# A change to a kernel

A Trainium2 kernel in Tile for eight cores. Each change is traced through the code before it is run; then its result is given, and at the end why.

## The reference

~~~python
import jax, jax.numpy as jnp
from jax import lax
import numpy as np
D_MODEL = 1024
BATCH = 1
SEQ = 256
DEPTH = 1
CHUNK = 64
N_META = 16
POOL_WIDTH = 512
POOL_WINDOWS = (2, 4, 8, 16)
POOL_GROUPS = len(POOL_WINDOWS)
POOL_GROUP_DIM = POOL_WIDTH // POOL_GROUPS
POOL_OUT_DIM = D_MODEL // POOL_GROUPS
CONV_WIDTH = 512
CONV_KERNEL = 31
N_BRANCHES = 2
IN_COLS = POOL_WIDTH + 2 * CONV_WIDTH + N_BRANCHES * D_MODEL
N_EXPERTS = 32
TOP_K = 4
D_EXPERT = D_MODEL
SWIGLU_LIMIT = 7.0
SWIGLU_ALPHA = 1.702
MOE_BLOCK = 256
RMS_EPS = 1e-5
LN_EPS = 1e-5
kernel_name = "hybrid_pool_conformerconv_moe_block"
def rmsnorm(x, g):
    xf = x.astype(jnp.float32)
    y = xf * lax.rsqrt(jnp.mean(xf * xf, axis=-1, keepdims=True) + RMS_EPS)
    return (y * g.astype(jnp.float32)).astype(x.dtype)
def pool_mixer(u, w_grp, scale):
    b, l, _ = u.shape
    uf = u.astype(jnp.float32)
    cs = jnp.cumsum(uf, axis=1)
    t = jnp.arange(1, l + 1, dtype=jnp.float32)[None, :, None]
    outs = []
    for g, w in enumerate(POOL_WINDOWS):
        c = cs[..., g * POOL_GROUP_DIM:(g + 1) * POOL_GROUP_DIM]
        c_prev = jnp.pad(c, ((0, 0), (w, 0), (0, 0)))[:, :l]
        mean = (c - c_prev) / jnp.minimum(t, float(w))
        outs.append(mean - uf[..., g * POOL_GROUP_DIM:(g + 1) * POOL_GROUP_DIM])
    d = jnp.stack(outs, axis=2).astype(u.dtype)
    y = jnp.einsum('blgc,gcd->blgd', d, w_grp).reshape(b, l, D_MODEL)
    return y * scale
def conformer_conv(v, gt, k_dw, b_dw, ln_g, ln_b, w_pw2, b_pw2):
    a = v * jax.nn.sigmoid(gt)
    c = lax.conv_general_dilated(
        a, k_dw[:, None, :], window_strides=(1,),
        padding=[(CONV_KERNEL - 1, 0)],
        dimension_numbers=('NWC', 'WIO', 'NWC'),
        feature_group_count=CONV_WIDTH) + b_dw
    cf = c.astype(jnp.float32)
    mu = jnp.mean(cf, axis=-1, keepdims=True)
    var = jnp.mean(jnp.square(cf - mu), axis=-1, keepdims=True)
    cn = ((cf - mu) * lax.rsqrt(var + LN_EPS) * ln_g.astype(jnp.float32)
          + ln_b.astype(jnp.float32)).astype(v.dtype)
    return jax.nn.silu(cn) @ w_pw2 + b_pw2
def moe_ffn(h, router_w, router_b, w_gu, b_gu, w_dn, b_dn):
    n_tok = h.shape[0]
    logits = h.astype(jnp.float32) @ router_w.astype(jnp.float32) + router_b.astype(jnp.float32)
    top_v, top_i = lax.top_k(logits, TOP_K)
    gates = jax.nn.softmax(top_v, axis=-1)
    n_assign = n_tok * TOP_K
    e_flat = top_i.reshape(-1)
    tok_flat = jnp.arange(n_assign, dtype=jnp.int32) // TOP_K
    g_flat = gates.reshape(-1)
    order = jnp.argsort(e_flat)
    se, stok, sg = e_flat[order], tok_flat[order], g_flat[order]
    counts = jnp.bincount(e_flat, length=N_EXPERTS)
    padded = (counts + MOE_BLOCK - 1) // MOE_BLOCK * MOE_BLOCK
    start = jnp.cumsum(counts) - counts
    pend = jnp.cumsum(padded)
    pstart = pend - padded
    dest = pstart[se] + jnp.arange(n_assign, dtype=jnp.int32) - start[se]
    n_blocks = -(-n_assign // MOE_BLOCK) + N_EXPERTS
    n_slots = n_blocks * MOE_BLOCK
    slot_tok = jnp.zeros((n_slots,), jnp.int32).at[dest].set(stok)
    slot_g = jnp.zeros((n_slots,), jnp.float32).at[dest].set(sg)
    block_e = jnp.minimum(
        jnp.searchsorted(pend, jnp.arange(n_blocks, dtype=pend.dtype) * MOE_BLOCK, side='right'),
        N_EXPERTS - 1)
    def expert_block(args):
        idx, gw, e = args
        xb = h[idx]
        gu = xb @ w_gu[e] + b_gu[e]
        gate, up = gu[:, :D_EXPERT], gu[:, D_EXPERT:]
        gate = jnp.minimum(gate, SWIGLU_LIMIT)
        up = jnp.clip(up, -SWIGLU_LIMIT, SWIGLU_LIMIT)
        act = (up + 1.0) * (gate * jax.nn.sigmoid(gate * SWIGLU_ALPHA))
        y = act @ w_dn[e] + b_dn[e]
        return y * gw[:, None].astype(y.dtype)
    y = lax.map(expert_block, (slot_tok.reshape(n_blocks, MOE_BLOCK),
                               slot_g.reshape(n_blocks, MOE_BLOCK), block_e))
    return jax.ops.segment_sum(y.reshape(n_slots, D_MODEL), slot_tok, num_segments=n_tok)
def setup_float32(seed: int = 0) -> dict:
    key = jax.random.key(0)
    ks = jax.random.split(key, 24)
    f32 = jnp.float32
    n = lambda k, s, sc: jax.random.normal(k, s, f32) * sc
    L_ = DEPTH
    return {
        "x": n(ks[0], (BATCH, SEQ, D_MODEL), 1.0),
        "meta_tokens": n(ks[1], (N_META, D_MODEL), 1.0),
        "norm_mix_g": 1.0 + n(ks[2], (L_, D_MODEL), 0.05),
        "w_in": n(ks[3], (L_, D_MODEL, IN_COLS), D_MODEL ** -0.5),
        "b_in": n(ks[4], (L_, IN_COLS), 0.02),
        "w_pool_grp": n(ks[5], (L_, POOL_GROUPS, POOL_GROUP_DIM, POOL_OUT_DIM), POOL_GROUP_DIM ** -0.5),
        "pool_scale": 1.0 + n(ks[6], (L_, D_MODEL), 0.1),
        "w_dwconv": n(ks[7], (L_, CONV_KERNEL, CONV_WIDTH), CONV_KERNEL ** -0.5),
        "b_dwconv": n(ks[8], (L_, CONV_WIDTH), 0.02),
        "conv_ln_g": 1.0 + n(ks[9], (L_, CONV_WIDTH), 0.05),
        "conv_ln_b": n(ks[10], (L_, CONV_WIDTH), 0.02),
        "w_pw2": n(ks[11], (L_, CONV_WIDTH, D_MODEL), CONV_WIDTH ** -0.5),
        "b_pw2": n(ks[12], (L_, D_MODEL), 0.02),
        "w_out": n(ks[13], (L_, D_MODEL, D_MODEL), D_MODEL ** -0.5),
        "norm_ffn_g": 1.0 + n(ks[14], (L_, D_MODEL), 0.05),
        "router_w": n(ks[15], (L_, D_MODEL, N_EXPERTS), D_MODEL ** -0.5),
        "router_b": n(ks[16], (L_, N_EXPERTS), 0.01),
        "w_gate_up": n(ks[17], (L_, N_EXPERTS, D_MODEL, 2 * D_EXPERT), D_MODEL ** -0.5),
        "b_gate_up": n(ks[18], (L_, N_EXPERTS, 2 * D_EXPERT), 0.02),
        "w_down": n(ks[19], (L_, N_EXPERTS, D_EXPERT, D_MODEL), D_EXPERT ** -0.5),
        "b_down": n(ks[20], (L_, N_EXPERTS, D_MODEL), 0.02),
        "norm_final_g": 1.0 + n(ks[21], (D_MODEL,), 0.05),
    }
def reference_float32(x, meta_tokens, norm_mix_g, w_in, b_in, w_pool_grp, pool_scale,
              w_dwconv, b_dwconv, conv_ln_g, conv_ln_b, w_pw2, b_pw2, w_out,
              norm_ffn_g, router_w, router_b, w_gate_up, b_gate_up, w_down, b_down,
              norm_final_g):
    bsz, seq, d = x.shape
    meta = jnp.broadcast_to(meta_tokens[None].astype(x.dtype), (bsz, N_META, d))
    h = jnp.concatenate([meta, x], axis=1)
    length = seq + N_META
    c0 = POOL_WIDTH
    c1 = c0 + CONV_WIDTH
    c2 = c1 + CONV_WIDTH
    c3 = c2 + D_MODEL
    for l in range(DEPTH):
        xn = rmsnorm(h, norm_mix_g[l])
        proj = xn @ w_in[l] + b_in[l]
        u = proj[..., :c0]
        v = proj[..., c0:c1]
        gt = proj[..., c1:c2]
        g_a = proj[..., c2:c3]
        g_b = proj[..., c3:]
        y_a = pool_mixer(u, w_pool_grp[l], pool_scale[l])
        y_b = conformer_conv(v, gt, w_dwconv[l], b_dwconv[l], conv_ln_g[l], conv_ln_b[l],
                             w_pw2[l], b_pw2[l])
        mixed = jax.nn.sigmoid(g_a) * y_a + jax.nn.sigmoid(g_b) * y_b
        h = h + mixed @ w_out[l]
        hn = rmsnorm(h, norm_ffn_g[l]).reshape(bsz * length, d)
        h = h + moe_ffn(hn, router_w[l], router_b[l], w_gate_up[l], b_gate_up[l],
                        w_down[l], b_down[l]).reshape(bsz, length, d)
    h = rmsnorm(h, norm_final_g)
    return h[:, N_META:]
_drawn_inputs = setup_float32
def setup_float32(seed=0):
    import zlib
    import numpy as np
    out = dict(_drawn_inputs(seed))
    spreads = {}
    factors = {'b_gate_up': 5.768, 'b_down': 6.568}
    for name, (base, spread) in spreads.items():
        noise = np.random.default_rng([zlib.crc32(name.encode()), seed]).standard_normal(out[name].shape)
        drawn = base * np.exp(spread * noise) if base else spread * noise
        out[name] = __import__('jax').numpy.asarray(drawn.astype(out[name].dtype))
    for name, factor in factors.items():
        out[name] = (out[name] * factor).astype(out[name].dtype)
    return out
def setup_inputs():
    return {k: jnp.asarray(v).astype(jnp.bfloat16) for k, v in setup_float32(0).items()}
def reference(**inputs):
    out = reference_float32(**{k: v.astype(jnp.float32) for k, v in inputs.items()})
    return jax.tree.map(lambda v: v.astype(jnp.bfloat16), out)
~~~

## The kernel

This version passes the check below. Parts that the changes do not touch are left out, as marked.

~~~python
import concourse.bass as bass
from concourse import mybir
BF = mybir.dt.bfloat16
F32 = mybir.dt.float32
HF = mybir.dt.float16
ALU = mybir.AluOpType
ACT = mybir.ActivationFunctionType
AX = mybir.AxisListType
C8 = ("core_a", "core_b", "hbm")
RG = [list(range(8))]
D = 1024
NM = 16
L = 272
NE = 4
CAP = 64
EPS = 1e-5
def input_shard_spec():
    return {
        "w_pool_grp": (None, ("core_a", "core_b"), None, "hbm"),
        "pool_scale": (None, C8),
        "w_dwconv": (None, None, C8),
        "b_dwconv": (None, C8),
# ... lines 23 to 30 left out
def kernel(tc, ins, outs):
    nc = tc.nc
    out = outs[0]
    def sync_dep(later, earlier, why):
        tc.add_manual_dep(
            later.ins, earlier.ins.name,
            mybir.DependencyInfo(mybir.DependencyClass.Sync, mybir.DependencyReason.DATA),
            reason=why)
    def after(later, earlier):
        tc.add_manual_dep(
            later.ins, earlier.ins.name,
            mybir.DependencyInfo(mybir.DependencyClass.NoSync, mybir.DependencyReason.DATA),
            reason="issue order")
    import contextlib
    with contextlib.ExitStack() as st:
        cst = st.enter_context(tc.tile_pool(name="cst", bufs=1))
        wp = st.enter_context(tc.tile_pool(name="wp", bufs=2))
        wpc = st.enter_context(tc.tile_pool(name="wpc", bufs=1))
        est = contextlib.ExitStack()
        sb = est.enter_context(tc.tile_pool(name="sb", bufs=1))
        c_all = cst.tile([128, 8, 128], HF, name="c_all")
        recv1 = cst.tile([128, 2048], HF, name="recv1")
        hn_all = cst.tile([128, 8, 256], HF, name="hn_all")
        g_all = cst.tile([128, 2, 32], F32, name="g_all")
        recv2 = cst.tile([128, 2048], HF, name="recv2")
        o_all = cst.tile([128, 8, 130], F32, name="o_all")
        ones = cst.tile([128, 128], BF, name="ones")
        nc.vector.memset(ones[:], 1.0)
        ident = cst.tile([128, 128], BF, name="ident")
        nc.gpsimd.affine_select(ident[:], ones[:], pattern=[[-1, 128]], base=0, channel_multiplier=1,
                                compare_op=ALU.is_equal, fill=0.0)
        identh = cst.tile([128, 128], HF, name="identh")
        nc.vector.tensor_copy(identh[:], ident[:])
        tri = cst.tile([128, 128], BF, name="tri")
        nc.gpsimd.affine_select(tri[:], ones[:], pattern=[[1, 128]], base=0, channel_multiplier=-1,
                                compare_op=ALU.is_gt, fill=0.0)
        iota1 = cst.tile([128, CAP], F32, name="iota1")
        nc.gpsimd.iota(iota1[:], pattern=[[1, CAP]], base=1, channel_multiplier=0,
                       allow_small_or_imprecise_dtypes=True)
        nhalf = cst.tile([128, 4], F32, name="nhalf")
        nc.vector.memset(nhalf[:], -0.5)
        eps1 = cst.tile([128, 1], F32, name="eps1")
        nc.vector.memset(eps1[:], EPS)
        warm = cst.tile([128, 4], F32, name="warm")
# ... lines 75 to 78 left out
        prev = []
        def paced(n, **kw):
            i_ = nc.sync.dma_start(**kw)
            if len(prev) >= 3:
                sync_dep(i_, prev[-3], "pace")
            prev.extend([i_] * n)
        def load_gu(e, pool, ks=range(8), pairs=0):
            if len(gu_t) == e:
                gu_t.append([])
            for k in ks:
                if k % 2 == 0:
                    t_ = pool.tile([128, 2, 2048], BF, name=f"gu{k}", tag=f"gu{k}")
                    gu_t[e] += [t_[:, 0], t_[:, 1]]
                    if k < pairs:
                        paced(2, out=t_[:], in_=wgu[0, e, k * 128:(k + 2) * 128, :].rearrange("(a p) n -> p a n", p=128))
                if k >= pairs:
                    paced(1, out=gu_t[e][k], in_=wgu[0, e, k * 128:(k + 1) * 128, :])
        def load_dn(e, pool, pairs=False):
            d_l = []
            if pairs:
                for k in range(2):
                    t_ = pool.tile([128, 2, 2, 1024], BF, name=f"dnp{k}", tag=f"dnp{k}")
# ... lines 101 to 105 left out
            for k in range(4):
                t_ = pool.tile([128, 2048], BF, name=f"dn{k}", tag=f"dn{k}")
# ... lines 108 to 117 left out
        xt = [sb.tile([128, D], BF, name=f"x{i}") for i in range(2)]
        xm = sb.tile([NM, D], BF, name="xm", tag="xm")
        w_in = sb.tile([128, 8, 512], BF, name="w_in")
        wi = ins["w_in"][0].rearrange("(k p) n -> p k n", p=128)
        rows = sb.tile([64, 128], BF, name="rows")
        b5 = sb.tile([1, 512], BF, name="b5")
# ... lines 124 to 147 left out
        bdw = sb.tile([1, 64], BF, name="bdw")
        nc.gpsimd.dma_start(out=bdw[:], in_=ins["b_dwconv"][:, :])
        w_pool = sb.tile([128, 128], BF, name="w_pool")
# ... lines 151 to 156 left out
        sel = cst.tile([128, 2, 32], HF, name="sel")
# ... lines 158 to 162 left out
        identf = cst.tile([128, 128], F32, name="identf")
        nc.vector.tensor_copy(identf[:], ident[:])
        m4 = cst.tile([128, 128], F32, name="m4")
        id32 = cst.tile([128, 32], F32, name="id32")
# ... lines 167 to 169 left out
        ident2 = cst.tile([128, 64], BF, name="ident2")
        nc.vector.tensor_tensor(ident2[:], ident[:, 0:64], ident[:, 64:128], op=ALU.add)
        ptab = cst.tile([128, 8, 4], F32, name="ptab")
# ... lines 173 to 175 left out
        pcoef = cst.tile([128, 4], F32, name="pcoef")
        vpid = nc.vector.partition_id()
        selx = cst.tile([128, 2, 32], BF, name="selx")
# ... lines 179 to 182 left out
        with tc.collective(replica_groups=RG, shared_outs=[c_all[:], recv1[:], hn_all[:], g_all[:], recv2[:], o_all[:]],
                           sems=9) as cc:
            s_c, s_r1, s_hn, s_g, s_f0, s_f2, s_f3, s_o, s_o3 = cc.sems
            with tc.psum_pool(name="psA", bufs=8) as pp:
                def bank(dt=F32):
                    n = 512 if dt == F32 else 1024
                    return pp.tile([128, n], dt, name="bank", tag="bank")
                pr_ps = bank(BF)
                nc.tensor.transpose(pr_ps[:, 0:64], rows[:], ident[0:64, 0:64])
                cols = cst.tile([128, 64], F32, name="cols")
# ... lines 193 to 195 left out
                onel = sb.tile([1, L], BF, name="onel")
                nc.vector.memset(onel[:], 1.0)
                ss = sb.tile([128, 3], F32, name="ss")
                nc.vector.memset(ss[:], 1.0)
                junk = sb.tile([128, D], BF, name="junk", tag="tA0")
                junk2 = sb.tile([128, D], BF, name="junk2", tag="tA1")
# ... lines 202 to 204 left out
                junk3 = sb.tile([NM, D], BF, name="junk3", tag="tC")
                nc.scalar.activation(junk3[:], xm[:], ACT.Square, accum_out=ss[0:NM, 2:3])
                rs = sb.tile([128, 3], F32, name="rs")
                nc.vector.tensor_scalar(rs[:], ss[:], 1.0 / D, EPS, op0=ALU.mult, op1=ALU.add)
                pow_i = nc.gpsimd.tensor_tensor(rs[:], rs[:], nhalf[:, 0:3], op=ALU.pow)
                wdiag = sb.tile([128, 16, 64], BF, name="wdiag")
# ... lines 211 to 213 left out
                after(wd_i, pow_i)
                def pool_dma(**kw):
                    after(nc.gpsimd.dma_start(**kw), wd_i)
                w_pw2 = sb.tile([128, 4, 128], BF, name="w_pw2")
                pool_dma(out=w_pw2[:], in_=ins["w_pw2"][0].rearrange("(p k) n -> p k n", k=4))
                lnr = sb.tile([1, 1024], BF, name="lnr")
                gfr = sb.tile([1, 1024], BF, name="gfr", tag="xm")
# ... lines 221 to 223 left out
                w_out = sb.tile([128, D], BF, name="w_out")
                pool_dma(out=w_out[:], in_=ins["w_out"][0])
                rw = sb.tile([128, 8, 32], BF, name="rw")
                pool_dma(out=rw[:], in_=ins["router_w"][0].rearrange("(p k) n -> p k n", k=8))
                rb = sb.tile([1, 32], BF, name="rb")
                pool_dma(out=rb[:], in_=ins["router_b"][:, :])
                bgu = cst.tile([9, NE, 2, 128], BF, name="bgu")
# ... lines 231 to 233 left out
                bdn = cst.tile([NE, D], BF, name="bdn")
                pool_dma(out=bdn[:], in_=ins["b_down"][0])
                gfin = sb.tile([4, 256], BF, name="gfin")
                pool_dma(out=gfin[:], in_=ins["norm_final_g"].rearrange("(q f) -> q f", q=4))
                e8 = cst.tile([9, 8, 64], BF, name="e8")
# ... lines 239 to 241 left out
                q4 = cst.tile([4, 4, 32], BF, name="q4")
# ... lines 243 to 246 left out
                xs = [sb.tile([128, D], HF, name=f"xs{i}", tag=f"tA{i}") for i in range(2)]
                xsm = sb.tile([NM, D], HF, name="xsm", tag="tC")
# ... lines 249 to 251 left out
                xT = sb.tile([128, 8, L], HF, name="xT", tag="tD")
                for k in range(8):
# ... lines 254 to 260 left out
                    else:
                        nc.vector.tensor_scalar(xT[:, k, :], tp[:, 0:L], g_mix(k), None, op0=ALU.mult)
                def proj(c0, t0):
                    ps = bank()
                    nc.tensor.matmul(ps[:, 0:L - t0], b5[:, c0:c0 + 128], onel[:, t0:L], start=True, stop=False)
                    for k in range(8):
                        nc.tensor.matmul(ps[:, 0:L - t0], w_in[:, k, c0:c0 + 128], xT[:, k, t0:L],
                                         start=False, stop=k == 7)
                    return ps
                ps_vg = proj(128, 0)
                a2 = sb.tile([128, 288], HF, name="a2")
                nc.vector.memset(a2[:], 0.0)
                sg = sb.tile([128, L], F32, name="sg", tag="sg")
                nc.scalar.activation(sg[0:64, :], ps_vg[64:128, 0:L], ACT.Sigmoid)
                nc.vector.tensor_tensor(a2[0:64, 14:14 + L], ps_vg[0:64, 0:L], sg[0:64, :], op=ALU.mult)
                nc.scalar.copy(a2[64:128, 13:13 + L], a2[0:64, 14:14 + L])
                ps_u = proj(0, 0)
                c_ps = bank()
                for t in range(2):
                    o_ = c_ps[:, t * 64:(t + 1) * 64]
                    nc.tensor.matmul(o_, ones[0:1, :], bdw[:], start=True, stop=False)
                    for pr in range(16):
                        k0 = 2 * pr + t * 128
                        nc.tensor.matmul(o_, a2[:, k0:k0 + 128], wdiag[:, pr, :], start=False, stop=pr == 15)
                c_sb = sb.tile([128, 128], HF, name="c_sb")
                nc.scalar.copy(c_sb[:], c_ps[:, 0:128])
                inc = cc.remote_dma_broadcast_einops(c_all[:], c_sb[:], remote_sem=s_c, repeat="R p f -> S p R f")
                cc.wait_inc(s_c, inc, acquire=[c_all[:]])
                rw32 = sb.tile([128, 8, 32], F32, name="rw32")
# ... lines 290 to 292 left out
                sga = sb.tile([128, 256], F32, name="sga")
                sgb = sb.tile([128, 256], F32, name="sgb")
                nc.scalar.activation(sga[:], ps_ga[:, 0:256], ACT.Sigmoid)
                nc.scalar.activation(sgb[:], ps_gb[:, 0:256], ACT.Sigmoid)
                u = sb.tile([128, L], F32, name="u", tag="u")
                nc.vector.tensor_copy(u[:], ps_u[:, 0:L])
                win = [u]
                for i, w in enumerate((1, 2, 4, 8)):
                    s_ = sb.tile([128, L], F32, name=f"win{i}", tag="win", bufs=3)
                    lo = 2 * w - 1
                    nc.vector.tensor_tensor(s_[:, lo:L], win[-1][:, lo:L], win[-1][:, lo - w:L - w], op=ALU.add)
                    win.append(s_)
                dacc = u
                for g in range(4):
                    n_ = sb.tile([128, 256], HF if g == 3 else F32, name=f"dacc{g}", tag="dacc", bufs=2)
                    nc.vector.scalar_tensor_tensor(out=n_[:], in0=win[g + 1][:, NM:L], scalar=pcoef[:, g:g + 1],
                                                   in1=u[:, NM:L] if g == 0 else dacc[:], op0=ALU.mult,
                                                   op1=ALU.subtract if g == 0 else ALU.add)
                    dacc = n_
                ya_ps = bank()
                nc.tensor.matmul(ya_ps[:, 0:256], w_pool[:], dacc[:], start=True, stop=True)
                m1 = sb.tile([128, 256], F32, name="m1")
                nc.vector.scalar_tensor_tensor(out=m1[:], in0=ya_ps[:, 0:256], scalar=cols[:, 16:17], in1=sga[:],
                                               op0=ALU.mult, op1=ALU.mult)
                ln_ps = bank()
                for k in range(16):
                    src = lnr[:, 0:512] if k < 4 else lnr[:, 512:1024] if k < 8 else gfr[:]
                    m = 4 if k < 8 else 8
                    nc.tensor.matmul(ln_ps[:, k:k + 1], src.rearrange("o (c k) -> o k c", k=m)[:, k % m, :], ones[0:1, 0:1],
                                     start=True, stop=True, skip_group_check=True)
                lnf = sb.tile([128, 16], F32, name="lnf")
                nc.scalar.copy(lnf[:], ln_ps[:, 0:16])
                st6 = sb.tile([128, 2, 6], F32, name="st6")
                mv = sb.tile([128, 2, 2], F32, name="mv")
                cn = sb.tile([128, 2, 512], HF, name="cn", tag="tA0")
                lrs = sb.tile([128, 2], F32, name="lrs")
                cview = c_all[:].rearrange("p r (t c) -> p t r c", t=2)
                ccop = sb.tile([128, 2, 512], HF, name="ccop", tag="tA1")
# ... lines 331 to 336 left out
                for t in range(2):
                    nc.vector.tensor_scalar(cn[:, t, :], ccop[:, t, :], mv[:, t, 0:1], lrs[:, t:t + 1],
                                            op0=ALU.subtract, op1=ALU.mult)
                sl = sb.tile([128, 4, 256], HF, name="sl", tag="tC")
                yb_ps = bank()
                for k in range(4):
                    tp = bank(HF)
                    for t in range(2):
                        nc.tensor.transpose(tp[:, t * 128:(t + 1) * 128], cn[:, t, :].rearrange("p (c k) -> p k c", k=4)[:, k, :], identh[:])
                    nc.scalar.activation(sl[:, k, :], tp[:, 0:256], ACT.Silu, scale=lnf[:, k:k + 1], bias=lnf[:, 4 + k:5 + k])
                    nc.tensor.matmul(yb_ps[:, 0:256], w_pw2[:, k, :], sl[:, k, :], start=k == 0, stop=k == 3)
                m2 = sb.tile([128, 256], F32, name="m2", tag="sg")
                nc.vector.scalar_tensor_tensor(out=m2[:], in0=yb_ps[:, 0:256], scalar=cols[:, 17:18], in1=sgb[:],
                                               op0=ALU.add, op1=ALU.mult)
                mixed = sb.tile([128, 256], HF, name="mixed")
                nc.vector.tensor_tensor(mixed[:], m1[:], m2[:], op=ALU.add)
                part1 = sb.tile([128, 2048], HF, name="part1", tag="tD")
# ... lines 354 to 368 left out
                gfb = cst.tile([128, 256], F32, name="gfb")
                nc.scalar.copy(gfb[:], gf_ps[:, 0:256])
                rb_ps = bank()
                nc.tensor.matmul(rb_ps[0:32, 0:32], ones[0:1, 0:32], rb[:], start=True, stop=True)
                rbb = sb.tile([32, 32], F32, name="rbb")
# ... lines 374 to 376 left out
                for t in range(2):
                    for q in range(4):
                        nc.tensor.matmul(hq_ps[q * 32:(q + 1) * 32, 0:256], selx[:, t, :], xt[t][:, q * 256:(q + 1) * 256],
                                         start=t == 0, stop=False, tile_position=(0, q * 32), skip_group_check=True)
                for t in range(2):
                    for k in range(8):
                        nc.tensor.matmul(hT_ps[:, k * 32:(k + 1) * 32],
                                         xt[t][:].rearrange("r (c k) -> r k c", k=8)[:, k, :], selx[:, t, :],
                                         start=t == 0 and k == 0, stop=False, skip_group_check=True)
                for t in range(2):
                    for q in range(4):
                        nc.tensor.matmul(hq_ps[q * 32:(q + 1) * 32, 0:256], sel[:, t, :],
                                         recv1[:, t * 1024 + q * 256:t * 1024 + (q + 1) * 256],
                                         start=False, stop=t == 1, tile_position=(0, q * 32), skip_group_check=True)
                for t in range(2):
                    for k in range(8):
                        nc.tensor.matmul(hT_ps[:, k * 32:(k + 1) * 32],
                                         recv1[:, t * 1024:(t + 1) * 1024].rearrange("r (c k) -> r k c", k=8)[:, k, :],
                                         sel[:, t, :],
                                         start=False, stop=t == 1, skip_group_check=True)
                hq = cst.tile([128, 256], F32, name="hq")
                nc.vector.tensor_copy(hq[:], hq_ps[:, 0:256])
                ssq = sb.tile([128, 1], F32, name="ssq")
                hjunk = sb.tile([128, 256], BF, name="hjunk")
                nc.scalar.activation(hjunk[:], hq_ps[:, 0:256], ACT.Square, accum_out=ssq[:])
                hgT = sb.tile([128, 8, 32], F32, name="hgT", tag="u")
                nc.vector.tensor_tensor(hgT[:], hT_ps[:, 0:256].rearrange("p (k t) -> p k t", k=8),
                                        lnf[:, 8:16].unsqueeze(2).to_broadcast([128, 8, 32]), op=ALU.mult)
                sm_ps = bank()
                nc.tensor.matmul(sm_ps[:, 0:1], m4[:], ssq[:], start=True, stop=True)
                hrs = sb.tile([128, 1], F32, name="hrs")
                nc.vector.tensor_scalar(hrs[:], sm_ps[:, 0:1], 1.0 / D, EPS, op0=ALU.mult, op1=ALU.add)
                nc.gpsimd.tensor_tensor(hrs[:], hrs[:], nhalf[:, 0:1], op=ALU.pow)
                hnq = sb.tile([128, 256], HF, name="hnq")
                nc.vector.tensor_scalar(hnq[:], hq[:], hrs[:], None, op0=ALU.mult)
                inc = cc.remote_dma_broadcast_einops(hn_all[:], hnq[:], remote_sem=s_hn,
                                                     repeat="R (i j) f -> S (R j) i f", sizes={"j": 16})
# ... lines 414 to 417 left out
                lg = sb.tile([32, 32], F32, name="lg")
                nc.vector.scalar_tensor_tensor(out=lg[:], in0=lg_ps[0:32, 0:32], scalar=hrs[0:32, :], in1=rbb[:],
                                               op0=ALU.mult, op1=ALU.add)
                m8 = sb.tile([32, 8], F32, name="m8")
                nc.vector.max(out=m8[:], in_=lg[:])
                nm = sb.tile([32, 1], F32, name="nm")
                nc.vector.tensor_scalar(nm[:], m8[:, 0:1], -1.0, None, op0=ALU.mult)
                ex = sb.tile([32, 32], F32, name="ex")
                nc.scalar.activation(ex[:], lg[:], ACT.Exp, bias=nm[:])
                exm = sb.tile([32, 32], F32, name="exm")
                es = sb.tile([32, 1], F32, name="es")
                nc.vector.scalar_tensor_tensor(out=exm[:], in0=lg[:], scalar=m8[:, 3:4], in1=ex[:], op0=ALU.is_ge,
                                               op1=ALU.mult, accum_out=es[:])
                nc.vector.reciprocal(es[:], es[:])
                gt = sb.tile([32, 32], F32, name="gt")
                nc.vector.tensor_scalar(gt[:], exm[:], es[:], None, op0=ALU.mult)
                inc = cc.remote_dma_broadcast_einops(g_all[:], gt[:], remote_sem=s_g,
                                                     repeat="R (t j) e -> S (R j) t e", sizes={"j": 16})
                cc.wait_inc(s_g, inc, acquire=[g_all[:]])
            est.close()
            wp3 = st.enter_context(tc.tile_pool(name="wp3", bufs=1, reuse_waits="tile"))
            lt = st.enter_context(tc.tile_pool(name="lt", bufs=1, reuse_waits="tile"))
# ... lines 440 to 442 left out
            with tc.psum_pool(name="acc", bufs=1) as pacc, tc.psum_pool(name="pf", bufs=1) as pf, \
                    tc.psum_pool(name="psB", bufs=3) as pp:
                def bank(dt=F32):
                    n = 512 if dt == F32 else 1024
                    return pp.tile([128, n], dt, name="bankB", tag="bankB")
                g4 = lt.tile([128, 2, 4], F32, name="g4")
                nc.vector.tensor_copy(g4[:], g_all[:, :, bass.ds(vpid * 4, 4)])
                g4b = lt.tile([128, 2, 4], BF, name="g4b")
                nc.vector.tensor_copy(g4b[:], g4[:])
                mk = lt.tile([128, 2, 4], BF, name="mk")
                nc.vector.tensor_scalar(mk[:], g4[:], 0.0, None, op0=ALU.is_gt)
                rk_ps = bank()
                nc.tensor.matmul(rk_ps[:, 0:4], tri[:], mk[:, 0, :], start=True, stop=True)
                nc.tensor.matmul(rk_ps[:, 4:8], tri[:], mk[:, 1, :], start=True, stop=False)
                nc.tensor.matmul(rk_ps[:, 4:8], ones[:], mk[:, 0, :], start=False, stop=True)
                pos = lt.tile([128, 8], F32, name="pos")
                nc.vector.scalar_tensor_tensor(out=pos[:], in0=rk_ps[:, 0:8], scalar=1.0,
                                               in1=mk[:].rearrange("p t e -> p (t e)"), op0=ALU.add, op1=ALU.mult)
                S = lt.tile([128, 8, CAP], HF, name="S")
                nc.vector.tensor_tensor(S[:], iota1[:].unsqueeze(1).to_broadcast([128, 8, CAP]),
                                        pos[:].unsqueeze(2).to_broadcast([128, 8, CAP]), op=ALU.is_equal)
                xg = lt.tile([128, 8, NE * CAP], HF, name="xg")
                for k in range(8):
# ... lines 466 to 471 left out
                    if k % 2:
                        nc.scalar.activation(xg[:, k, :], ps[:, 0:256], ACT.Copy, scale=g_ffn(k))
                    else:
                        nc.vector.tensor_scalar(xg[:, k, :], ps[:, 0:256], g_ffn(k), None, op0=ALU.mult)
                sgT = lt.tile([128, NE, 2, 128], HF, name="sgT")
                for t in range(2):
                    Sg = lt.tile([128, NE, 2, CAP], HF, name=f"Sg{t}")
                    nc.gpsimd.tensor_tensor(Sg[:, :, 0, :], S[:, t * 4:(t + 1) * 4, :],
                                            g4b[:, t, :].unsqueeze(2).to_broadcast([128, NE, CAP]), op=ALU.mult)
                    nc.gpsimd.tensor_copy(Sg[:, :, 1, :], Sg[:, :, 0, :])
                    ps = bank(HF)
                    for e in range(NE):
                        nc.tensor.transpose(ps[:, e * 128:(e + 1) * 128], Sg[:, e].rearrange("p a s -> p (a s)"),
                                            identh[:])
                    nc.vector.tensor_copy(sgT[:, :, t, :], ps[:, 0:512].rearrange("p (e n) -> p e n", e=NE))
                for t in range(2):
                    nc.tensor.matmul(rk_ps[0:1, 8:12], ones[:, 0:1], mk[:, t, :], start=t == 0, stop=t == 1)
                cntf = lt.tile([1, 8], F32, name="cntf")
                nc.vector.tensor_copy(cntf[:, 0:4], rk_ps[0:1, 8:12])
                nc.vector.tensor_reduce(out=cntf[:, 4:5], in_=rk_ps[0:1, 8:12], axis=AX.X, op=ALU.max)
                cnt_i = lt.tile([1, 8], mybir.dt.int32, name="cnt_i")
                nc.vector.tensor_copy(cnt_i[:, 0:5], cntf[:, 0:5])
                cnt = nc.values_load(cnt_i[0:1, 4:5], min_val=0, max_val=256)
                g4T = lt.tile([4, 2, 128], BF, name="g4T")
# ... lines 496 to 499 left out
                acc = [[pacc.tile([128, 512], F32, name=f"acc{t}{h}") for h in range(2)] for t in range(2)]
                for t in range(2):
                    for h in range(2):
                        nc.tensor.matmul(acc[t][h][:], g4T[:, t, :], bdn[:].rearrange("e (q h f) -> e q h f", h=2, f=128)[:, :, h, :], start=True, stop=False,
                                         skip_group_check=True)
                def act(pg, pu, sfx, last=False):
                    n = 1 if sfx else 2
                    ga = lt.tile([128, 512], HF, name="ga" + sfx, bufs=n)
                    nc.vector.tensor_scalar(ga[:], pg[:], 7.0, None, op0=ALU.min)
                    sg_ = lt.tile([128, 512], HF, name="sgm" + sfx, bufs=n)
                    sig_i = nc.scalar.activation(sg_[:], ga[:], ACT.Sigmoid, scale=1.702)
                    if last:
                        after(nc.scalar.activation(warm[:], ones[:, 0:4], ACT.Sqrt), sig_i)
                    up = lt.tile([128, 512], HF, name="up" + sfx, bufs=n)
                    nc.vector.tensor_scalar(up[:], pu[:], 8.0, -6.0, op0=ALU.min, op1=ALU.max)
                    nc.vector.tensor_tensor(ga[:], up[:], ga[:], op=ALU.mult)
                    av = lt.tile([128, 8, CAP], HF, name="av" + sfx, bufs=n)
                    nc.vector.tensor_tensor(av[:].rearrange("p m s -> p (m s)"), ga[:], sg_[:], op=ALU.mult)
                    return av
                def gate_up(e):
                    pg, pu = bank(), bank()
                    for gi, ps in ((0, pg), (1, pu)):
                        nc.tensor.matmul(ps[:], bgu[:, e, gi, :], e8[:].rearrange("a b c -> a (b c)"), start=True,
                                         stop=False, skip_group_check=True)
                    for k in range(8):
                        if k == 4:
                            yield
                        for gi, ps in ((0, pg), (1, pu)):
                            for m in range(8):
                                c0 = gi * 1024 + m * 128
                                nc.tensor.matmul(ps[:, m * CAP:(m + 1) * CAP], gu_t[e][k][:, c0:c0 + 128],
                                                 xg[:, k, e * CAP:(e + 1) * CAP],
                                                 start=False, stop=k == 7, skip_group_check=True)
                    yield act(pg, pu, "", e == NE - 1)
                def down(av, dw, sfx=""):
                    py = bank()
                    for k in range(8):
                        for h in range(2):
                            nc.tensor.matmul(py[h * 64:(h + 1) * 64, :], av[:, k, :],
                                             dw[k // 2][:, k % 2, :].rearrange("p (q h f) -> p q h f", h=2,
                                                                                               f=128)[:, :, h, :],
                                             start=k == 0, stop=k == 7, tile_position=(0, h * 64), skip_group_check=True)
                    ysb = lt.tile([128, 512], HF, name="ysb" + sfx, bufs=1 if sfx else 2)
                    nc.scalar.copy(ysb[:], py[:])
                    return ysb
                def combine(sc, ysb):
                    for t in range(2):
                        for h in range(2):
                            nc.tensor.matmul(acc[t][h][:], sc(t)[h * 64:(h + 1) * 64, :],
                                             ysb[h * 64:(h + 1) * 64, :], start=False, stop=False,
                                             tile_position=(h * 64, 0), skip_group_check=True)
                def down_q(c, av):
                    py = bank()
                    for k in range(8):
                        for h in range(2):
                            nc.tensor.matmul(py[h * 64:(h + 1) * 64, 0:128], av[:, k, :],
                                             dn_t[NE - 1][c][:, k, h * 128:(h + 1) * 128], start=k == 0, stop=k == 7,
                                             tile_position=(0, h * 64), skip_group_check=True)
                    yq = lt.tile([128, 128], HF, name="yq", bufs=2)
                    if c == 1:
                        nc.vector.tensor_copy(yq[:], py[:, 0:128])
                    else:
                        nc.scalar.copy(yq[:], py[:, 0:128])
                    return yq
                def combine_q(c, yq):
                    for t in range(2):
                        for h in range(2):
                            nc.tensor.matmul(acc[t][h][:, c * 128:(c + 1) * 128], sgT[h * 64:(h + 1) * 64, NE - 1, t, :],
                                             yq[h * 64:(h + 1) * 64, :], start=False, stop=True,
                                             tile_position=(h * 64, 0), skip_group_check=True)
                fgu_ = wp.tile([128, 2, 2048], BF, name="gu0", tag="gu0")
                fgu = [fgu_[:, k] for k in range(2)]
                fdn = [wp.tile([128, 2048], BF, name=f"dn{k}", tag=f"dn{k}") for k in range(4)]
                def overflow():
                    with tc.If(cnt > CAP, preferred_fallthrough_block=False), tc.For_i(0, NE, 1) as e:
                        pe = lt.tile([128, 2], F32, name="pe")
                        nc.vector.tensor_copy(pe[:].unsqueeze(2), pos[:].rearrange("p (t e) -> p t e", t=2)[:, :, bass.ds(e, 1)])
                        ge = lt.tile([128, 2], F32, name="ge")
                        nc.vector.tensor_copy(ge[:].unsqueeze(2), g4[:, :, bass.ds(e, 1)])
                        be = lt.tile([9, 2, 128], BF, name="be")
                        nc.vector.tensor_copy(be[:], bgu[:, bass.ds(e, 1)].rearrange("m a g p -> m (a g) p"))
                        ce = nc.values_load(cnt_i[0:1, bass.ds(e, 1)], min_val=0, max_val=256)
                        with tc.For_i(CAP, ce, CAP):
                            nc.vector.tensor_scalar(pe[:], pe[:], -float(CAP), None, op0=ALU.add)
                            So = lt.tile([128, 2, CAP], HF, name="So")
                            nc.vector.tensor_tensor(So[:], iota1[:].unsqueeze(1).to_broadcast([128, 2, CAP]),
                                                    pe[:].unsqueeze(2).to_broadcast([128, 2, CAP]), op=ALU.is_equal)
                            Sgo = lt.tile([128, 2, 2, CAP], HF, name="Sgo")
                            for a in range(2):
                                nc.vector.tensor_tensor(Sgo[:, :, a, :], So[:], ge[:].unsqueeze(2).to_broadcast(
                                    [128, 2, CAP]), op=ALU.mult)
                            ps = bank()
                            for k in range(8):
# ... lines 593 to 596 left out
                            xo = lt.tile([128, 8, CAP], HF, name="xo")
                            nc.vector.tensor_tensor(xo[:], ps[:].rearrange("p (k s) -> p k s", k=8),
                                                    cols[:, 8:16].unsqueeze(2).to_broadcast([128, 8, CAP]), op=ALU.mult)
                            ps = bank(HF)
                            for t in range(2):
                                nc.tensor.transpose(ps[:, t * 128:(t + 1) * 128], Sgo[:, t].rearrange("p a s -> p (a s)"),
                                                    identh[:])
                            sgo = lt.tile([128, 2, 128], HF, name="sgo")
                            nc.vector.tensor_copy(sgo[:].rearrange("p t n -> p (t n)"), ps[:, 0:256])
                            pg, pu = bank(), bank()
                            for gi, ps in ((0, pg), (1, pu)):
                                nc.tensor.matmul(ps[:], be[:, gi, :], e8[:].rearrange("a b c -> a (b c)"), start=True,
                                                 stop=False, skip_group_check=True)
                            with tc.For_i(0, 8, 2) as k:
                                xk = lt.tile([128, 2, CAP], HF, name="xk")
                                nc.vector.tensor_copy(xk[:], xo[:, bass.ds(k, 2), :])
                                for a in range(2):
                                    nc.gpsimd.dma_start(out=fgu[a], in_=wgu[0, bass.ds(e, 1), bass.ds((k + a) * 128, 128), :]
                                                        .rearrange("a p n -> (a p) n"))
                                for a in range(2):
                                    for gi, ps in ((0, pg), (1, pu)):
                                        for m in range(8):
                                            c0 = gi * 1024 + m * 128
                                            nc.tensor.matmul(ps[:, m * CAP:(m + 1) * CAP], fgu[a][:, c0:c0 + 128],
                                                             xk[:, a, :], start=False, stop=True, skip_group_check=True)
                            for k in range(4):
                                nc.gpsimd.dma_start(
                                    out=fdn[k][:].rearrange("p (a n) -> p a n", a=2),
                                    in_=wdn[0, bass.ds(e, 1), k * 256:(k + 1) * 256, :].rearrange("o (a p) n -> p (o a) n", p=128))
                            av = act(pg, pu, "o")
                            yo = down(av, [t_[:].rearrange("p (a n) -> p a n", a=2) for t_ in fdn], "o")
                            combine(lambda t: sgo[:, t, :], yo)
                f_a = pf.tile([128, 512], F32, name="f_a")
                def residual(h, ps):
                    nc.tensor.matmul(ps[:, 0:128], identf[:], hq[:, h * 128:(h + 1) * 128], start=True, stop=False,
                                     skip_group_check=True)
                fjunk = lt.tile([128, 256], BF, name="fjunk")
                oq = lt.tile([128, 130], F32, name="oq")
                def send_f(qs, sem):
                    r = slice(qs[0] * 512, (qs[-1] + 1) * 512)
                    return cc.remote_dma_broadcast_einops(
                        recv2[:, r], part2[:, qs[0]:qs[-1] + 1].rearrange("p q t f -> p (q t f)"), remote_sem=sem,
                        rearrange="R (S j) f -> S (R j) f")
                def sum_q(qs):
                    for h, ps in enumerate((f_a, f_b)):
                        for t in range(2):
                            for q in qs:
                                o = q * 512 + t * 256 + h * 128
                                nc.tensor.matmul(ps[q * 32:(q + 1) * 32, 0:128], sel[:, t, :], recv2[:, o:o + 128],
                                                 start=False, stop=t == 1, tile_position=(0, q * 32),
                                                 skip_group_check=True)
                def send_o(qs, sem):
                    r = slice(qs[0] * 32, (qs[-1] + 1) * 32)
                    gain = []
                    for h, ps in ((1, f_b), (0, f_a)):
                        gain.append(nc.vector.tensor_tensor(oq[r, h * 64:(h + 1) * 64].bitcast(BF), ps[r, 0:128],
                                                            gfb[r, h * 128:(h + 1) * 128], op=ALU.mult))
                    after(gain[1], gain[0])
                    for h, ps in ((0, f_a), (1, f_b)):
                        nc.scalar.activation(fjunk[r, h * 128:(h + 1) * 128], ps[r, 0:128], ACT.Square,
                                             accum_out=oq[r, 128 + h:129 + h])
                    return cc.remote_dma_broadcast_einops(
                        o_all[:, qs[0] * 2:qs[-1] * 2 + 2, :], oq[r, :], remote_sem=sem,
                        repeat="R (i j) f -> S (R j) i f", sizes={"j": 16})
                def evac(c0, c1):
                    for t in range(2):
                        for h, cp in ((0, nc.vector.tensor_copy), (1, nc.scalar.copy)):
                            cp(part2[:, c0:c1, t, h * 128:(h + 1) * 128],
                               acc[t][h][:, c0 * 128:c1 * 128].rearrange("p (q f) -> p q f", f=128))
                with tc.manual_schedule(engines={mybir.EngineType.PE}):
                    residual(0, f_a)
                    g = [gate_up(e) for e in range(NE)]
                    run = lambda e: [v for v in g[e]][-1]
                    av0 = run(0)
                    av1 = run(1)
                    y0 = down(av0, dn_t[0])
                    av2 = run(2)
                    combine(lambda t: sgT[:, 0, t, :], y0)
                    y1 = down(av1, dn_t[1])
                    combine(lambda t: sgT[:, 1, t, :], y1)
                    overflow()
                    next(g[3])
                    y2 = down(av2, dn_t[2])
                    av3 = next(g[3])
                    combine(lambda t: sgT[:, 2, t, :], y2)
                    part2 = lt.tile([128, 4, 2, 256], HF, name="part2")
                    y0 = down_q(0, av3)
                    y1 = down_q(1, av3)
                    combine_q(0, y0)
                    combine_q(1, y1)
                    evac(0, 2)
                    inc0 = send_f([0, 1], s_f0)
                    f_b = bank()
                    residual(1, f_b)
                    y2 = down_q(2, av3)
                    combine_q(2, y2)
                    evac(2, 3)
                    inc2 = send_f([2], s_f2)
                    y3 = down_q(3, av3)
                    combine_q(3, y3)
                    evac(3, 4)
                    inc3 = send_f([3], s_f3)
                    cc.wait_inc(s_f0, inc0, acquire=[recv2[:, 0:1024]])
                    sum_q([0, 1])
                    cc.wait_inc(s_f2, inc2, acquire=[recv2[:, 1024:1536]])
                    sum_q([2])
                    inco = send_o([0, 1, 2], s_o)
                    cc.wait_inc(s_f3, inc3, acquire=[recv2[:, 1536:2048]])
                    sum_q([3])
                    inco3 = send_o([3], s_o3)
                cc.wait_inc(s_o, inco, acquire=[o_all[:, 0:6, :]])
                cc.wait_inc(s_o3, inco3, acquire=[o_all[:, 6:8, :]])
                ssa = lt.tile([128, 2], F32, name="ssa")
                nc.vector.tensor_reduce(out=ssa[:], in_=o_all[:, :, 128:130].rearrange(
                    "p (q t) o -> p t q o", t=2), axis=AX.XY, op=ALU.add)
                nc.scalar.activation(ssa[:], ssa[:], ACT.Sqrt, scale=1.0 / D, bias=eps1[:])
                nc.vector.reciprocal(ssa[:], ssa[:])
                oo = lt.tile([128, 2, 4, 256], BF, name="oo", tag="xg")
                ov = out[0].rearrange("(t p) d -> p t d", t=2)
                ob = o_all[:].bitcast(BF).rearrange("p (q t) f -> p t q f", t=2)
                for t, qa, qb, eng in ((0, 0, 2, nc.vector), (0, 2, 4, nc.scalar), (1, 0, 4, nc.vector)):
                    o_ = oo[:, t, qa:qb]
                    if eng is nc.vector:
                        nc.vector.tensor_scalar(o_, ob[:, t, qa:qb, 0:256], ssa[:, t:t + 1], None, op0=ALU.mult)
                    else:
                        nc.scalar.activation(o_, ob[:, t, qa:qb, 0:256], ACT.Copy, scale=ssa[:, t:t + 1])
                    nc.sync.dma_start(out=ov[:, t, qa * 256:qb * 256], in_=o_.rearrange("p q f -> p (q f)"))
~~~

## The check

Each version is built for the chip and then run in the instruction-level simulator with its race detector on. The run must end, and the outputs must be finite and agree with the reference within bounds. A version can fail by a data race, a semaphore race, a deadlock, NaN or inf, wrong values, a read of memory that it has not written, or a refusal by the build. The simulator fills memory that was never written with NaN and refuses most reads of bytes that still belong to an earlier tile. Tile gives a tile its slot at its first write; tiles of one tag take their slots in the order in which the code first writes them, while other ready work may be reordered; a deadlock over slots is found when the kernel is built. The race detector takes semaphore waits and drains, with what follows from them, as order. Queue order serves between TensorE's matmuls and transposes, except in the row-tile case below; on another engine it does not order a compute instruction's write after an earlier compute instruction's read, whatever the distance. It also counts as data races, when nothing orders them, two engines on one PSUM bank and 32-partition quadrant, reads included; two matmuls from different row tiles of one tiling mode into one bank and quadrant; and two Pool instructions in which different Q7 cores both read or both write the same 16 partitions, the cores being counted from each operand's start partition. A wait on an engine's compute instruction covers its earlier compute instructions. Most reads of SBUF or PSUM bytes last written under another tensor's name are refused, padding included.

## Change 1, to the kernel above

~~~diff
--- before.py
+++ after.py
@@ -647,14 +647,15 @@
                                                  skip_group_check=True)
                 def send_o(qs, sem):
                     r = slice(qs[0] * 32, (qs[-1] + 1) * 32)
-                    gain = []
-                    for h, ps in ((1, f_b), (0, f_a)):
-                        gain.append(nc.vector.tensor_tensor(oq[r, h * 64:(h + 1) * 64].bitcast(BF), ps[r, 0:128],
-                                                            gfb[r, h * 128:(h + 1) * 128], op=ALU.mult))
-                    after(gain[1], gain[0])
-                    for h, ps in ((0, f_a), (1, f_b)):
-                        nc.scalar.activation(fjunk[r, h * 128:(h + 1) * 128], ps[r, 0:128], ACT.Square,
-                                             accum_out=oq[r, 128 + h:129 + h])
+                    def gain(h, ps):
+                        return nc.vector.tensor_tensor(oq[r, h * 64:(h + 1) * 64].bitcast(BF), ps[r, 0:128],
+                                                       gfb[r, h * 128:(h + 1) * 128], op=ALU.mult)
+                    def square(h, ps):
+                        return nc.scalar.activation(fjunk[r, h * 128:(h + 1) * 128], ps[r, 0:128], ACT.Square,
+                                                    accum_out=oq[r, 128 + h:129 + h])
+                    first = gain(1, f_b), square(0, f_a)
+                    after(gain(0, f_a), first[0])
+                    after(square(1, f_b), first[1])
                     return cc.remote_dma_broadcast_einops(
                         o_all[:, qs[0] * 2:qs[-1] * 2 + 2, :], oq[r, :], remote_sem=sem,
                         repeat="R (i j) f -> S (R j) i f", sizes={"j": 16})
@@ -663,6 +664,10 @@
                         for h, cp in ((0, nc.vector.tensor_copy), (1, nc.scalar.copy)):
                             cp(part2[:, c0:c1, t, h * 128:(h + 1) * 128],
                                acc[t][h][:, c0 * 128:c1 * 128].rearrange("p (q f) -> p q f", f=128))
+                def keep_warm(n):
+                    for _ in range(n):
+                        nc.tensor.matmul(f_a[:, 256:512], identh[:], xg[:, 0, :], start=True, stop=True,
+                                         skip_group_check=True)
                 with tc.manual_schedule(engines={mybir.EngineType.PE}):
                     residual(0, f_a)
                     g = [gate_up(e) for e in range(NE)]
@@ -678,6 +683,7 @@
                     next(g[3])
                     y2 = down(av2, dn_t[2])
                     av3 = next(g[3])
+                    keep_warm(9)
                     combine(lambda t: sgT[:, 2, t, :], y2)
                     part2 = lt.tile([128, 4, 2, 256], HF, name="part2")
                     y0 = down_q(0, av3)
~~~

### Trace

1. The diff, hunk by hunk.
 - Hunk 1 (`send_o`): the `gain` list and the Square loop become two helpers, called in the order gain(1, f_b), square(0, f_a), gain(0, f_a), square(1, f_b), with two `after` edges. Buffers touched: f_a, f_b, gfb, oq, fjunk.
 - Hunk 2: a new helper `keep_warm(n)` issues n matmuls into `f_a[:, 256:512]`, stationary `identh[:]`, moving `xg[:, 0, :]`, with `start=True, stop=True`.
 - Hunk 3: `keep_warm(9)` is called between `av3 = next(g[3])` and `combine(lambda t: sgT[:, 2, t, :], y2)`.

2. Hunk 1, indices. For qs=[0,1,2], r = 0:96. Gain h=1 writes `oq[r, 64:128]` F32, seen as 128 BF elements; gain h=0 writes `oq[r, 0:64]`. The input `ps[r, 0:128]` is 128 wide and `gfb[r, h*128:(h+1)*128]` is 128 wide. Square h writes `oq[r, 128+h]` and `fjunk[r, h*128:...]`. These are the same operands as before, so shapes and coverage of oq (columns 0 to 129) are unchanged. For qs=[3], r = 96:128, likewise. Each gain has one PSUM input and one SBUF input, and writes SBUF. VectorE and ScalarE may both read PSUM.

3. Hunk 1, order. Could the new interleaving let VectorE and ScalarE meet in one bank? First pair: VectorE on f_b, ScalarE on f_a, different tiles and so different banks. Second pair: VectorE on f_a, traced after ScalarE's f_a read; ScalarE on f_b, traced after VectorE's f_b read. Tile orders same-bank accesses of two engines within a tensor, in trace order. So gain(0, f_a) waits for square(0, f_a), and square(1, f_b) waits for gain(1, f_b).
 Could the added edges close a cycle? `after(gain(0, f_a), first[0])` is VectorE after its own earlier instruction; `after(square(1, f_b), first[1])` is ScalarE after its own earlier one. Every edge points from a later-traced instruction to an earlier one, so no cycle forms. The evaluation `after(gain(0, f_a), first[0])` passes the returned instruction as `later`, and both helpers return it. The broadcast reads `oq[r, :]` after all four writers through Tile's tracking. Nothing fails in this hunk.

4. The send of quarters 0 to 2 against `sum_q([3])`: the latter writes partitions 96:128 of f_a and f_b, quadrant 3, while the gains read partitions 0:96, quadrants 0 to 2. The quadrants differ, and the Tile dependencies cover the rest. `send_o([3])` reads quadrant 3 after `sum_q([3])`.

5. Hunk 2, operands. `identh` is [128,128] HF, built by `nc.vector.tensor_copy(identh[:], ident[:])` in setup. `xg` is [128, 8, 256] HF, since NE * CAP = 256; `xg[:, 0, :]` is written at k=0, an even k, by `nc.vector.tensor_scalar(xg[:, k, :], ps[:, 0:256], g_ffn(k), ...)`. Both operands share a dtype. The output is 256 fp32 columns of f_a, bytes 1024 to 2048 of one 2 KiB bank, within the 512-column limit. So the instruction is legal.
 Could xg's slot have moved to `oo` (tag "xg") by then? `oo` is first written by the scaling at the very end, after both `wait_inc` on s_o and s_o3, and its slot waits for xg's readers. The added reads come earlier in the text, so xg still owns its bytes.

6. Neighbours on TensorE. PE is under `tc.manual_schedule(engines={mybir.EngineType.PE})`, so the nine matmuls sit in the text's place: after the last gate_up matmuls of expert 3, before `combine` of expert 2. They use the full array, as does residual. The next `combine` uses row tiles (h*64, 0), but writes the acc banks and not f_a. No other engine touches f_a before `send_o`. Hence no bank collision and no row-tile conflict on f_a.

7. The bits of f_a. Question: what does `start=True` on columns 256:512 do to columns 0:128 of the same bank?
 The first PE instruction in the schedule is `residual(0, f_a)`, that is `nc.tensor.matmul(ps[:, 0:128], identf[:], hq[:, h * 128:(h + 1) * 128], start=True, stop=False, ...)`. It leaves f_a[:, 0:128] = hq[:, 0:128] with the written-bits set on columns 0:128 in all four quadrants. The group stays open, since `sum_q` is to add onto it.
 f_a is `pf.tile([128, 512], F32)`, 2048 bytes per partition, exactly one bank. So columns 0:128 and 256:512 are in one bank.
 The Trainium skill's PSUM page states that a first-matmul flag clears the bits, not the data, over the whole 2 KiB bank for every 32-partition quadrant the output touches. The output here has 128 partitions, so all four quadrants are cleared.

8. Trip by trip. Trip 1 of `keep_warm`: bits of columns 0:512 are cleared, then those of 256:512 are set; the data in 0:128 is still hq but its bits are clear. Trips 5 and 9 do the same; after the ninth, bits 0:128 are clear in quadrants 0 to 3.
 Is there anything between then and `sum_q` that sets them again? The later calls are combine, down_q, combine_q, evac, `residual(1, f_b)` on another bank, and the sends. None writes f_a; `residual(0, f_a)` is not called again.
 `sum_q([0, 1])`, h=0, ps=f_a, t=0, q=0: `nc.tensor.matmul(ps[q * 32:(q + 1) * 32, 0:128], sel[:, t, :], recv2[:, o:o + 128], start=False, ...)`, o=0. The bit is clear, so the matmul overwrites: f_a[0:32, 0:128] = the t=0 partial, with hq gone, and sets the bits. At t=1, o=256, the bits are set, so it adds. q=1 goes the same way on partitions 32:64. `sum_q([2])` and `sum_q([3])` meet clear bits in quadrants 2 and 3 and also overwrite at t=0.
 So for h=0 the final f_a[:, 0:128] holds the summed MoE output alone, without the residual stream hq[:, 0:128]. The other half, f_b, has its residual issued after `keep_warm` into its own bank and keeps it.

9. Does the loss reach the output? `gain(0, f_a)` scales f_a into `oq[r, 0:64]`, and `square(0, f_a)` gives half the sum of squares. Those go to o_all, then to `ssa` and the output. In every 256-column quarter, columns 0 to 127 lack h = x + mixer output, whose size is about that of x drawn at unit scale. The other columns get a wrong normaliser as well. The values remain finite, since f_a's 0:128 is written and the sum of squares is positive.

10. Could the build or detector stop this first? The added matmuls pass `skip_group_check=True`, as do residual and sum_q, so no group check is asked for. All accesses to f_a up to `send_o` are TensorE's, in queue order. Space is unchanged, since no tile is added. The left-out parts of `overflow` print no use of f_a in the lines visible, and they precede `keep_warm` in any case.

11. Weighing. Hunk 1 is a reordering closed by same-bank dependencies in trace order. The certain fault is the zero region: nine `start=True` matmuls into f_a's bank fall between `residual(0, f_a)` and the `start=False` sums. That fault does not depend on timing, as PE order is fixed by the manual schedule. The forecast is finite but wrong values, with no race or refusal before them.

Verdict before the run: it gives wrong values (chance of passing: 3 in 100).

### Result

The version gave wrong values.

~~~text
AssertionError: relative error 6.906596e-01 > 2e-2
assert 0.6906595787482739 < 0.02
~~~

## Trying a fix

Steps 7 and 8 found this fault: the relative error of 6.906596e-01 against 2e-2 fits f_a without hq, cleared by `start=True` in `keep_warm`. One repair is to leave the bits of columns 0:128 set; dropping that flag keeps the nine matmuls and `residual(0, f_a)` in place.

~~~diff
--- before.py
+++ after.py
@@ -667,5 +667,5 @@
                 def keep_warm(n):
                     for _ in range(n):
-                        nc.tensor.matmul(f_a[:, 256:512], identh[:], xg[:, 0, :], start=True, stop=True,
+                        nc.tensor.matmul(f_a[:, 256:512], identh[:], xg[:, 0, :], start=False, stop=True,
                                          skip_group_check=True)
                 with tc.manual_schedule(engines={mybir.EngineType.PE}):
~~~

`residual(0, f_a)` has cleared the whole bank's bits, so the first added matmul overwrites columns 256:512 and the other eight add nine finite copies in all, which nothing reads. Columns 0:128 keep hq and their bits, so `sum_q` adds. The remaining risk is a refusal of `start=False` on columns without a start of their own, but `hT_ps` is filled that way. Space and order stay the same; a fault hidden in the new `send_o` order is unlikely. Chance of passing: 95 in 100.

The patched version passed the check.

The run confirms that the new `start=False` cures the fault in the simulator; the patched version was not run on a chip. It adds no order and gives up no part of the change. The new `send_o` passed along with it, though no run tested that hunk alone. In the first cause, "hq, cleared by `start=True`" is inexact: the flag clears only the bits, and `sum_q` then overwrites hq. In the forecast, the other eight matmuls add eight copies, which with the first makes nine.

## Why change 1 failed

By the Trainium skill's PSUM page, a first-matmul flag clears the written-bits over the whole 2 KiB bank in each quadrant that its output touches, whichever columns it writes. Before the change, no printed matmul with `start=True` came between `residual(0, f_a)` and the sums in that bank, which kept hq's first half open for adding. A chip would be harmed too: the page gives the clearing as measured on trn2, with wrong numbers and no error.

The trace in hindsight. Steps 7 and 8 decided it, and they hold. The passing run of the patched version, which keeps the new `send_o` and the added operands, bears out steps 3 and 10: neither caused a refusal or a race in the simulator. Step 10 touched the left-out parts of `overflow`, but the verdict did not rest on them.

To carry over. When filler matmuls are added to unused columns of a PSUM bank, check whether a `start` flag of theirs falls between the opening matmul and a later `start=False` matmul of another group in that bank and quadrant.
